# A change to a kernel

A Trainium2 kernel in raw Bass. Each change is traced through the code before it is run; then its result is given, and at the end why.

## The inputs

From the reference program:

~~~python
D_MODEL = 1024
BATCH = 1
SEQ = 512
DEPTH = 1
MLSTM_HEADS = 4
MLSTM_HEAD_DIM = D_MODEL // 8
MLSTM_WIDTH = MLSTM_HEADS * MLSTM_HEAD_DIM
HGRN_HEADS = 4
HGRN_HEAD_DIM = D_MODEL // 8
HGRN_WIDTH = HGRN_HEADS * HGRN_HEAD_DIM
MIX_WIDTH = MLSTM_WIDTH + HGRN_WIDTH
CONV_WIDTH = 4
MLSTM_CHUNK = 64
HGRN_CHUNK = 16
D_FF = ((8 * D_MODEL // 3 + 255) // 256) * 256
FFN_RESIDUAL_WEIGHT = 0.5
EPS = 1e-6
N_MOD = 9
M_NEG = -1e30
PROJ_SPLITS = [MLSTM_WIDTH, MLSTM_WIDTH, MLSTM_WIDTH, MLSTM_WIDTH, 2 * MLSTM_HEADS,
               HGRN_WIDTH, HGRN_WIDTH, HGRN_WIDTH, HGRN_WIDTH]
PROJ_WIDTH = sum(PROJ_SPLITS)
PROJ_IDX = list(np.cumsum(PROJ_SPLITS)[:-1])
DEPTH_2 = 2
GRID_W = 64
N_MIXERS = 2
NA_HEADS = 16
NA_HEAD_DIM = D_MODEL // NA_HEADS
NA_KH = 8
NA_KW = 16
DA_HEADS = 8
DA_HEAD_DIM = D_MODEL // (2 * DA_HEADS)
Q_BLOCK = 128
T5_BUCKETS = 32
T5_MAX_DIST = 128
D_FF_2 = 2816
CONV_WIDTH_2 = 3
PLE_DIM = 256
N_NORMS = 5
N_A_LAYERS = (DEPTH_2 + 1) // 2
def setup_inputs(seed=0):
    out = dict(first_inputs(seed))
    for name, value in second_inputs(seed + 1).items():
        if name != "x":
            out[name + "_2"] = value
    return out
def setup_inputs(seed=0):
    import zlib
    import numpy as np
    out = dict(_drawn_inputs(seed))
    spreads = {}
    factors = {'ffn1_pre_g': 4.535,
     'ffn1_post_g': 5.387,
     'mlstm_conv_b': 37.939,
     'hgrn_norm_g': 13.445,
     'ffn2_pre_g': 4.961,
     'ffn2_post_g': 6.058,
     't5_table_2': 8.0,
     'ffn_conv_b_2': 3.868,
     'mlstm_norm_g': 4.097,
     'da_subln_g_2': 7.377,
     'hgrn_lb_logits': 3.153}
    for name, (base, spread) in spreads.items():
        noise = np.random.default_rng([zlib.crc32(name.encode()), seed]).standard_normal(out[name].shape)
        drawn = base * np.exp(spread * noise) if base else spread * noise
        out[name] = __import__('jax').numpy.asarray(drawn.astype(out[name].dtype))
    for name, factor in factors.items():
        out[name] = (out[name] * factor).astype(out[name].dtype)
    return out
~~~

## The kernel

This version passes the check below. Parts that the changes do not touch are left out, as marked.

~~~python
from contextlib import ExitStack
import numpy as np
import concourse.bass as bass
from concourse import mybir
F32 = mybir.dt.float32
F32R = mybir.dt.float32r
U8 = mybir.dt.uint8
ALU = mybir.AluOpType
ACT = mybir.ActivationFunctionType
P = 128
D = 1024
S = 512
KT = D // P
F = 2816
FT = F // P
UC = 256
UNIT = KT * UC
J = F // UC
TT = S // P
NH = 4
# ... lines 21 to 41 left out
DEFER = (6, 8, 10, 11, 13, 15)
# ... lines 43 to 49 left out
        self.eng, self.sem, self.n = eng, sem, 0
# ... lines 51 to 58 left out
def build(nc, A, out):
    ctx = ExitStack()
    with ctx:
        def sb(name, shape, dt=F32, where=ctx):
            return where.enter_context(nc.sbuf_tensor(name, shape, dt))
        def sem(name):
            return ctx.enter_context(nc.semaphore(name))
# ... lines 66 to 68 left out
        with ExitStack() as c:
            yo_ffn = sb("yo_ffn", [P, KT, S], F32, c)
        with ExitStack() as c:
            ada_y = sb("ada_y", [P, 2, UNIT], F32, c)
        with ExitStack() as c:
            yo_att = sb("yo_att", [P, KT, S], F32, c)
# ... lines 75 to 82 stand in the diff
            t5rows = sb("t5rows", [8, BIAS_ROW], F32, c)
        yl = sb("yl", [P, KT, S], F32R)
        coef = sb("coef", [P, 6, KT])
        lbc = sb("lbc", [P, 4, NH])
        raw = sb("raw", [P, 2, UNIT])
        wh = sb("wh", [P, 4, KT, P], F32R)
        wl = sb("wl", [P, 4, KT, P], F32R)
# ... lines 90 to 99 left out
        lev = sb("lev", [P, 8, P], U8)
# ... lines 101 to 114 left out
        with ExitStack() as c:
            hidh = sb("hidh", [P, FT, S], F32R, c)
            hidl = sb("hidl", [P, FT, S], F32R, c)
        with ExitStack() as c:
            ada_z = sb("ada_z", [P, 11, UNIT], F32, c)
        with ExitStack() as c:
            mqk = sb("mqk", [P, 2 * NH, S], F32, c)
            mv = sb("mv", [P, TT, S], F32, c)
            mo = sb("mo", [P, NH, S], F32, c)
            hq = sb("hq", [P, NH, S], F32, c)
            hk = sb("hk", [P, NH, S], F32, c)
            hf = sb("hf", [P, NH, S], F32, c)
            hv = sb("hv", [P, TT, S], F32, c)
            hg = sb("hg", [P, NH, S], F32, c)
            att = sb("att", [P, 4, S], F32, c)
# ... lines 130 to 157 left out
        with ExitStack() as c:
            pproj = sb("pproj", [P, KT, S], F32, c)
            gh = sb("gh", [P, KT, S], F32R, c)
            gl = sb("gl", [P, KT, S], F32R, c)
        G = [ctx.enter_context(nc.psum_tensor(f"G{i}", [P, S], F32)) for i in range(4)]
        X = [ctx.enter_context(nc.psum_tensor(f"X{i}", [P, S], F32)) for i in range(4)]
        loaded = [sem("loaded0"), sem("loaded1")]
        hi = sem("hi")
        lo = sem("lo")
        done = sem("done")
        gfree = [sem(f"gfree{i}") for i in range(8)]
# ... lines 169 to 203 left out
        yh_ready = sem("yh_ready")
        y_ready = sem("y_ready")
# ... lines 206 to 228 left out
        nd_mm = sem("nd_mm")
        mt_mm = sem("mt_mm")
# ... lines 231 to 242 left out
        o_ready = sem("o_ready")
# ... lines 244 to 269 left out
        p_in = sem("p_in")
        ph_ready = sem("ph_ready")
# ... lines 272 to 277 stand in the diff
        W = {n: A[n][0] for n in ("ffn1_w_gate", "ffn1_w_up", "ffn1_w_down", "w_in", "w_out", "ffn2_w_gate",
                                  "ffn2_w_up", "ffn2_w_down", "na_w_qkv_2", "na_w_o_2", "da_w_qkv_2", "da_w_o_2")}
        def cols(w, c0, n=UC):
            return w[:, bass.ds(c0, n)].rearrange("(k p) n -> p k n", p=P)
        PS = G + X
        units = []
        UB = {}
        BB = {}
        TB = {}
        BANK = []
        ORD = []
        def phase(name, n_units, tiles, banks=None):
            UB[name], BB[name], TB[name] = len(units), 2 * len(units), len(BANK)
            units.extend([(name, i) for i in range(n_units)])
            for i in range(tiles):
                b = banks[i % len(banks)] if banks else (BANK[-1] + 1) % 4 if BANK else 0
                ORD.append(BANK.count(b))
                BANK.append(b)
        N_FFN_U = 2 * J + 4 * len(CHUNKS)
# ... lines 297 to 310 stand in the diff
        GATE = [lambda c: cols(W["ffn1_w_gate"], c), lambda c: cols(W["ffn2_w_gate"], c),
                lambda c: cols(A["ffn_w_in_2"][0], c), lambda c: cols(A["ffn_w_in_2"][1], c)]
        UP = [lambda c: cols(W["ffn1_w_up"], c), lambda c: cols(W["ffn2_w_up"], c),
              lambda c: cols(A["ffn_w_in_2"][0], c + F), lambda c: cols(A["ffn_w_in_2"][1], c + F)]
        DOWN = [W["ffn1_w_down"], W["ffn2_w_down"], A["ffn_w_out_2"][0], A["ffn_w_out_2"][1]]
        MIX = (("hf", 0), ("hq", 0), ("hi", 0), ("q", 0), ("v", 0), ("k", 0), ("if", 0), ("hf", 1), ("hq", 1),
# ... lines 317 to 320 left out
        QKV = [(kind, g) for g in range(4) for kind in range(3)]
# ... lines 322 to 330 left out
        for z, (kind, x) in enumerate(HEADS):
# ... lines 332 to 347 left out
            return [(BB["mix"] + b, *MIX[b // 2], b % 2, mix_tile(b // 2, b % 2)) for b in ended]
# ... lines 349 to 355 left out
        def unit_dma(n):
            name, i = units[n]
            slot = raw[:, n % 2, :]
            full = slot.rearrange("p (k n) -> p k n", n=UC)
# ... lines 360 to 370 left out
            if name == "mixo":
                return full, cols(W["w_out"], i * UC)
            layer = int(name[-1])
            if name.startswith("qkv"):
# ... lines 375 to 398 stand in the diff
                return ada_y[:, i // 4, :]
# ... lines 400 to 402 left out
        def evicted(eng, g):
            eng.wait_ge(gfree[BANK[g]], ORD[g] + 1)
        def all_evicted(eng, end):
            for b in range(4):
                eng.wait_ge(gfree[b], BANK[:end].count(b))
        def bank_free(eng, g):
            if ORD[g]:
                eng.wait_ge(gfree[BANK[g]], ORD[g])
# ... lines 411 to 433 left out
        def qk_place(x):
            i, r = divmod(x, 6)
            tile, lower = (aq, oh) if r < 2 else (ak, ol)
            n = 2 * i + r % 2
            return tile[:, n, :], qkh[:, 4 * (r // 2) + 2 * (i % 2) + r % 2, :], lower[:, n, :]
        def da_v(x):
# ... lines 440 to 445 stand in the diff
            return R[:, :] if x < 2 * NH else B2[:, 0, 0:S]
        WIN = ((0, 192, 0), (64, 256, 192), (192, 256, 192), (320, 192, 448))
# ... lines 448 to 462 left out
        rows_dram = nc.dram_tensor("t5_rows", (8, BIAS_ROW), F32, kind="Internal").ap()
# ... lines 464 to 469 stand in the diff
            ada = A["ada_w"][0].rearrange("(k p) n -> p k n", p=P)
            def load_ahead(i):
                sp.dma_start(ada_place(i).rearrange("p (k n) -> p k n", n=UC), ada[:, :, i * UC:(i + 1) * UC])\
                    .then_inc(ada_in[i], 16)
            def load(n):
                if n >= 2:
                    sp.wait_ge(lo, 2 * (n - 2) + 2)
                if units[n] == ("mix", GATE_UNIT):
                    full = raw[:, n % 2, :].rearrange("p (k n) -> p k n", n=UC)
# ... lines 479 to 484 stand in the diff
            load(1)
# ... lines 486 to 492 left out
            sp.wait_ge(row_mm, 2)
            load_ahead(10)
            sp.wait_ge(msum_ready, ADA_FIRST)
            load_ahead(12)
# ... lines 497 to 507 stand in the diff
                sp.dma_start(out.rearrange("(k p) t -> p k t", p=P)[:, k, :], h[:, k, :]).then_inc(out_sem, 16)
            sp.wait_ge(out_sem, 16 * KT)
        @block.gpsimd
        def _(pool):
# ... lines 512 to 525 left out
            def na_bands():
                pool.wait_ge(rpb_skew_out, 128)
                pool.wait_ge(done, BB["qkv0"])
                for p in range(8):
                    if p >= 2:
                        pool.wait_ge(nbias_ready, p - 1)
                    for m in range(2):
                        src = bass.AP(skew_dram.tensor, skew_dram.offset + (2 * p + m) * 16 * 8 * 480 + 7 * 32,
                                      [[8 * 480, 16], [480 - 32, 8], [1, UC]])
                        pool.dma_start(nhank[:, p % 2, m, :], src).then_inc(nhank_in[p % 2], 16)
                    if p % 2:
                        na_v(p // 2)
            def da_bands():
                pool.wait_ge(rows_skew_out, 16)
                pool.wait_ge(done, BB["qkv1"])
                for x in range(8):
                    if x >= 2:
                        pool.wait_ge(da_m, 8 * (x - 1))
# ... lines 544 to 549 stand in the diff
            for i in range(16, 36):
                if i > 16:
                    pool.wait_ge(msum_ready, ADA_SEQ.index(i - 1) + 1)
                pool.dma_start(ada_c.rearrange("p (k n) -> p k n", n=UC), ada[:, :, i * UC:(i + 1) * UC])\
# ... lines 554 to 560 left out
            for e, norm in enumerate(NORMS):
                if e == 2:
                    pool.wait_ge(rpb_out, 256)
                    for i in range(8):
                        pool.dma_start(skew_dram[:, i, :], rpb_dram.rearrange("h q r c -> (h q) (r c)"))\
                            .then_inc(rpb_skew_out, 16)
# ... lines 567 to 578 stand in the diff
                    da_bands()
        @block.scalar
        def _(act):
            st = Steps(act, act_sem)
            act.dma_start(vec[:, 0:NVEC], A["vecs"]).then_inc(vec_in, 16)
            act.dma_start(small[:, 0:8], A["small"]).then_inc(vec_in, 16)
            for k in range(KT):
                act.dma_start(h[:, k, :], A["xT"][k * P:(k + 1) * P, :]).then_inc(x_in[k], 16)
            act.dma_start(cst[:, :], A["consts"]).then_inc(consts_in, 16)
            act.wait_ge(vec_in, 32)
            nc.scalar.activation(silc[:, 0:KT], vec[:, VOFF["c"]:VOFF["c"] + KT], ACT.Silu).then_inc(setup_act, 1)
            def setup_loads():
                act.wait_ge(done, BB["ffn0"] + GU)
                act.dma_start(levels[:, :, :], A["levels"].rearrange("p (a s) -> p a s", a=2)).then_inc(setup_in, 16)
                act.dma_start(onehot[:, :], A["onehot"]).then_inc(setup_in, 16)
# ... lines 594 to 600 stand in the diff
                act.wait_ge(setup_pe, 3)
                nc.scalar.activation(lamc[:, 0:2], X[0][:, 0:2], ACT.Exp).then_inc(setup_act, 1)
                for i in range(2):
                    st.step(nc.scalar.activation(t5rows[:, i * S:(i + 1) * S], X[2 + i][0:8, :], ACT.Copy, scale=-1.0))
                st.wait()
                act.dma_start(rows_dram, t5rows[:, :]).then_inc(rows_out, 16)
            def split_hi(hh):
                if hh >= NB:
                    return
                n = hh // 2
# ... lines 611 to 622 stand in the diff
                    act.wait_ge(sq_acc, n - 1)
                nc.scalar.activation(C2[:, n % 2, :], src, ACT.Square, scale=1.0 / 32.0).then_inc(sq_ready, 1)
# ... lines 625 to 632 left out
            def root(e):
# ... lines 634 to 639 left out
                    act.wait_ge(ms_ready, POST[e])
                    of = ms[:, :]
# ... lines 642 to 650 stand in the diff
                        act.wait_ge(y_ready, n - 1)
                    st.do(nc.scalar.activation(B2[:, k % 2, 0:S], A2[:, k % 2, :], ACT.Identity,
                                               scale=scale[:, k:k + 1], bias=bias[:, k:k + 1]))
                    nc.scalar.activation(yh[:, k, :], B2[:, k % 2, 0:S], ACT.Copy).then_inc(yh_ready, 1)
# ... lines 655 to 660 left out
            def out_tile(e, k, b, g, yo):
                act.wait_ge(done, b + 1)
                square(e, k, PS[BANK[g]][:, :])
                nc.scalar.activation(yo[:, k, :], PS[BANK[g]][:, :], ACT.Identity, scale=post_scale(e)[:, k:k + 1])\
                    .then_inc(gfree[BANK[g]], 1)
# ... lines 666 to 672 left out
            def turn(n):
# ... lines 674 to 677 left out
                nc.scalar.activation(x, C2[:, 0, :], ACT.Copy).then_inc(h_turned, 1)
            def ffn(f, e):
                b0, g0, conv, hb = BB[f"ffn{f}"], TB[f"ffn{f}"], f >= 2, FT * f
                for j in range(J):
                    for i in range(2):
                        b, g = b0 + 4 * j + i, g0 + 4 * j + i
                        split_hi(b + 4)
                        act.wait_ge(done, b + 1)
                        if not conv:
# ... lines 687 to 691 left out
                            nc.scalar.activation(to, of, ACT.Silu).then_inc(gfree[BANK[g]], 1)
                    for i in range(2):
# ... lines 694 to 697 left out
                        if conv:
# ... lines 699 to 701 left out
                            bias = vec[:, VOFF["fconv_b"] + FT * (f - 2):VOFF["fconv_b"] + FT * (f - 1)]
                            nc.scalar.activation(A2[:, i, :], C2[:, i, :], ACT.Gelu_apprx_tanh,
                                                 bias=bias[:, 2 * j + i:2 * j + i + 1]).then_inc(sg_ready, 1)
                        evicted(act, g)
                        nc.scalar.activation(hidh[:, 2 * j + i, :], A2[:, i, :], ACT.Copy).then_inc(hidh_ready, 1)
                    if f == 1 and 1 <= j < KT + 2:
                        turn(j - 1)
                log_and_exp()
# ... lines 710 to 713 left out
                for s in range(12):
                    for t in range(2):
# ... lines 716 to 726 stand in the diff
                            out_tile(e, 2 * q + t, b, g0 + GU + 2 * q + t, yo_ffn)
                root(e)
                split_hi(b0 + GU + 24 + 3)
            def product(name, e, yo):
                for b in range(8):
# ... lines 732 to 739 stand in the diff
                act.wait_ge(ho_ready, x + 1)
# ... lines 741 to 749 left out
            def head_hi(x, to):
                act.wait_ge(ho2_ready, x + 1)
                nc.scalar.activation(to, A2[:, x % 2, :], ACT.Copy).then_inc(o_hi, 1)
            def mix():
                b0 = BB["mix"]
                def token_rows(dst, half, t, g):
                    to = dst[:, 2 * t:2 * t + 2, half * UC:(half + 1) * UC]
                    nc.scalar.activation(to, PS[BANK[g]][:, :].rearrange("p (a c) -> p a c", a=2), ACT.Copy)\
                        .then_inc(gfree[BANK[g]], 1)
                def log_f(t):
                    act.wait_ge(fg_ready, t + 1)
                    nc.scalar.activation(hf[:, t, :], hf[:, t, :], ACT.Ln).then_inc(ln_ready, 1)
# ... lines 762 to 767 left out
                def block(b, kind, half, t, g):
                    if kind in "qk":
                        act.wait_ge(done, b + 1)
# ... lines 771 to 778 left out
                    act.wait_ge(done, b + 1)
                    if kind in ("v", "hi"):
                        token_rows(mv if kind == "v" else hv, half, t, g)
                        if t:
                            split_hi(b + 3)
# ... lines 784 to 789 stand in the diff
                        if kind == "hg":
                            act.wait_ge(sc_mm, 2 * TT)
                        to = {"hf": hk, "hq": hq}[kind][:, c, :] if kind != "hg" else silu_hg(c)
                        nc.scalar.activation(to, bank[:, :], ACT.Copy).then_inc(gfree[BANK[g]], 1)
# ... lines 794 to 929 left out
            def qk_upper(x):
# ... lines 931 to 933 left out
                tile, upper, _ = qk_place(x)
# ... lines 935 to 986 left out
            def attend_da(e):
# ... lines 988 to 996 left out
                for t in range(34):
# ... lines 998 to 1008 left out
                    if q == 3 and x:
# ... lines 1010 to 1019 stand in the diff
                else:
                    act.wait_ge(ms_ready, POST[e])
                nc.scalar.activation(by_column(B2[:, t % 2, 0:S]), columns_of(h[:, t, :]), ACT.Copy).then_inc(h_back, 1)
            def gate(layer, e):
# ... lines 1024 to 1074 left out
            for layer in range(2):
# ... lines 1076 to 1081 left out
                    y_of_h(e + 2, k, H_BASE[e + 1], yh)
# ... lines 1083 to 1093 stand in the diff
        def _(dve):
            st = Steps(dve, dve_sem)
# ... lines 1096 to 1099 left out
            def setup_one():
                st.do(nc.vector.tensor_tensor(lbc[:, 0, :], lbv[:, 0:4], lbv[:, 4:8], ALU.max))
                st.step(nc.vector.tensor_tensor(lbv[:, 0:4], lbv[:, 0:4], lbc[:, 0, :], ALU.subtract))
                nc.vector.tensor_tensor(lbv[:, 4:8], lbv[:, 4:8], lbc[:, 0, :], ALU.subtract).then_inc(setup_dve, 1)
# ... lines 1104 to 1152 left out
            def split_lo(hh):
                if hh >= NB:
                    return
                dve.wait_ge(hi, hh + 1)
                src, place = half_parts(hh)
                nc.vector.tensor_tensor(place(wl), src, f32(place(wh)), ALU.subtract).then_inc(lo, 1)
# ... lines 1159 to 1185 left out
            def low_of_h(e, k, hi_part, dst):
                dve.wait_ge(yh_ready, KT * PRE[e] + k + 1)
                to, of, upper = dst[:, k, :], h[:, k, :], f32(hi_part[:, k, :])
# ... lines 1189 to 1238 left out
            def post(e, yo, hh=None, behind=None):
                root(e)
                upper, lower = (gh, gl) if e + 1 in (10, 15) else (yh, yl)
                def times_root(k):
                    st.step(nc.vector.tensor_tensor(yo[:, k, :], yo[:, k, :], R[:, :], ALU.mult))
                def add_h(k):
                    st.wait()
                    nc.vector.tensor_tensor(h[:, k, :], h[:, k, :], yo[:, k, :], ALU.add).then_inc(h_ready, 1)
                times_root(0)
                for k in range(KT):
                    add_h(k)
                    if k + 1 < KT:
                        times_root(k + 1)
                    low_of_h(e + 1, k, upper, lower)
                    if k == 0 and hh is not None:
                        split_lo(hh)
                split_lo(behind)
                join_sums(e)
            def ffn(f, e):
                b0, g0, conv, hb = BB[f"ffn{f}"], TB[f"ffn{f}"], f >= 2, FT * f
# ... lines 1259 to 1268 left out
                for j in range(J):
                    for i in range(2):
# ... lines 1271 to 1273 left out
                        if conv:
                            n = FT * (f - 2) + 2 * j + i
                            dve.wait_ge(done, b + 1)
                            nc.vector.tensor_tensor(B2[:, i, step:S + step], PS[BANK[g]][:, :], R[:, :], ALU.mult)\
                                .then_inc(gfree[BANK[g]], 1)
# ... lines 1279 to 1295 left out
                    for i in range(2):
                        b, g = b0 + 4 * j + 2 + i, g0 + 4 * j + 2 + i
                        split_lo(b + 4)
                        dve.wait_ge(done, b + 1)
                        if conv:
                            dve.wait_ge(sg_ready, FT * (f - 2) + 2 * j + i + 1)
                        else:
                            evicted(dve, g0 + 4 * j + i)
                        hid, up = A2[:, i, :], PS[BANK[g]][:, :]
                        if f == 1:
# ... lines 1306 to 1311 stand in the diff
                            weigh(seq)
# ... lines 1313 to 1323 left out
                for s in range(12):
                    for t in range(2):
                        if not (s == 11 and t == 1):
                            split_lo(b0 + GU + 2 * s + t + 4)
                        if f == 0 and s == 6 and t == 1:
# ... lines 1329 to 1338 stand in the diff
                    .then_inc(ho2_ready, 1)
            def head_lo(x, upper, lower):
                dve.wait_ge(o_hi, x + 9)
                nc.vector.tensor_tensor(lower, A2[:, x % 2, :], f32(upper), ALU.subtract).then_inc(o_ready, 1)
# ... lines 1343 to 1346 left out
            def mix():
# ... lines 1348 to 1353 left out
                def conv(b, n, g):
# ... lines 1355 to 1360 left out
                    nc.vector.scalar_tensor_tensor(mqk[:, n, 3:S], bank[:, 0:S - 3], w[:, 0:1], mqk[:, n, 3:S],
                                                   ALU.mult, ALU.add).then_inc(gfree[BANK[g]], 1)
                def block(b, kind, half, t, g):
                    if kind in "qk":
                        conv(b, 2 * half + t + (NH if kind == "k" else 0), g)
                    if kind == "mo":
                        dve.wait_ge(done, b + 1)
# ... lines 1368 to 1388 left out
                def level_sub(x, i):
                    half = 1 << (i - 1)
                    nb = S // (2 * half)
                    src = B2[:, 0 if i <= 7 else 1, 0:S].rearrange("p (b w) -> p b w", w=2 * half)
# ... lines 1393 to 1407 left out
                def level_copy(x, i):
# ... lines 1409 to 1417 left out
                    elif i <= 7:
                        def upper(ap):
# ... lines 1420 to 1440 left out
                def weight_scores(z, x, j):
# ... lines 1442 to 1444 left out
                    if j == 0:
                        dve.wait_ge(nd_mm, z)
                    nc.vector.scalar_tensor_tensor(att[:, j, P * j:S], X[2 + n % 2][:, 0:w], DH ** -0.5,
                                                   C2[:, n % 2, 0:w], ALU.mult, ALU.mult).then_inc(s_ready, 1)
                def finish(z, kind, x, f):
                    o = A2[:, z % 2, :]
                    if kind == "H":
                        if f == 0:
                            level_copy(x, LEVELS)
                        elif f == 1:
# ... lines 1455 to 1460 stand in the diff
                            dve.wait_ge(nd_mm, z + 1)
                            nc.vector.tensor_copy(o, G[2][:, :]).then_inc(ho_ready, 1)
                            dve.wait_ge(em_ready, x + 1)
                            dve.wait_ge(mt_mm, x + 1)
# ... lines 1465 to 1492 left out
                def gate_o(s):
# ... lines 1494 to 1498 left out
                    o, gate = (mo, hf[:, x, :]) if kind == "M" else (hg, silu_hg(x))
# ... lines 1500 to 1712 left out
            def gate(layer, e):
# ... lines 1714 to 1719 stand in the diff
                        dve.wait_ge(h_back, t + 1)
# ... lines 1721 to 1725 left out
                for t in range(KT):
                    g = g0 + t
                    dve.wait_ge(done, b0 + t + 1)
# ... lines 1729 to 1731 left out
                    nc.vector.tensor_tensor(to, of, by, ALU.mult).then_inc(gfree[BANK[g]], 1)
# ... lines 1733 to 1770 left out
            for layer in range(2):
# ... lines 1772 to 1774 left out
                    attend_da(e)
# ... lines 1776 to 1783 stand in the diff
        def _(pe):
# ... lines 1785 to 1824 left out
            def passes(bank, w_h, w_l, xh, xl, first, last, swap=False):
                for i, (w, x) in enumerate(((w_h, xh), (w_l, xh), (w_h, xl))):
                    a, b = (x, w) if swap else (w, x)
                    ins = nc.tensor.matmul(bank, a, b, start=first and i == 0, stop=last and i == 2)
                return ins
            def gemm(b, g, xh, xl, k0=0, kn=KT, k_all=KT, middle=None, at=None):
                s = b % 4
                pe.wait_ge(lo, b + 1)
# ... lines 1833 to 1839 left out
                ins.then_inc(done, 1)
            def opening(b, g, e, count, xh, xl, before=None):
                rounds = KT if count < 4 else KT - 2
                for k in range(rounds):
                    if before is not None:
                        before(k)
                    pe.wait_ge(yh_ready, KT * PRE[e] + k + 1)
                    for i in range(count):
                        if k == 0:
                            pe.wait_ge(lo, b + i + 1)
                            bank_free(pe, g + i)
                        s = (b + i) % 4
                        nc.tensor.matmul(PS[BANK[g + i]][:, :], wh[:, s, k, :], xh[:, k, :], start=k == 0, stop=False)
                        nc.tensor.matmul(PS[BANK[g + i]][:, :], wl[:, s, k, :], xh[:, k, :], start=False, stop=False)
                    pe.wait_ge(y_ready, KT * PRE[e] + k + 1)
                    for i in range(count):
# ... lines 1856 to 1862 stand in the diff
                        s = (b + i) % 4
                        for k in (KT - 2, KT - 1):
                            ins = passes(PS[BANK[g + i]][:, :], wh[:, s, k, :], wl[:, s, k, :], xh[:, k, :],
                                         xl[:, k, :], False, k == KT - 1)
                        ins.then_inc(done, 1)
# ... lines 1868 to 1870 left out
            def token_major_steps(b, g, t, xh, xl):
                n = b // 2
                s = 2 * (n % 2)
                pe.wait_ge(lo, 2 * n + 2)
# ... lines 1875 to 1883 left out
                ins.then_inc(done, 1)
# ... lines 1885 to 1908 left out
                        .then_inc(sq_acc, 1)
# ... lines 1910 to 1915 stand in the diff
                first = 3 if e in DEFER else 4
                opening(b0, g0, e, first, yh, yl, ada_pair if f == 0 else None)
                for x in range(first, GU):
# ... lines 1919 to 1934 left out
            def product(name, e, o_count, xh, xl, first=0):
                pe.wait_ge(o_ready, o_count)
# ... lines 1937 to 1980 left out
                yield from output_steps("mixo", 0, lambda n: o_tile(*O_ORDER[n]), moh, mol,
                                        lambda: pe.wait_ge(s_ready, TT * NH))
            def mix():
                b0, g0 = BB["mix"], TB["mix"]
# ... lines 1985 to 2146 left out
            def na_scores(s):
# ... lines 2148 to 2156 left out
                for i in range(2):
                    qt = 2 * u + i
                    k0, w, _ = WIN[qt]
# ... lines 2160 to 2248 left out
            def attend_da(e):
# ... lines 2250 to 2254 left out
                for t in range(34):
                    x, q = divmod(t, 4)
                    before, behind = da_steps(t)
# ... lines 2258 to 2271 left out
                for _ in side:
# ... lines 2273 to 2295 stand in the diff
                    ada_rows(5 + k // 2)
# ... lines 2297 to 2299 left out
            stat_each(0)
# ... lines 2301 to 2309 stand in the diff
                if layer == 0:
# ... lines 2311 to 2385 left out
~~~

## The check

Each version is built for the chip and then run in the instruction-level simulator with its race detector on. The run must end, and the outputs must be finite and agree with the reference within bounds. A version can fail by a data race, a semaphore race, a deadlock, NaN or inf, wrong values, a read of memory that it has not written, or a refusal by the build. The simulator fills memory that was never written with NaN and refuses most reads of bytes that still belong to an earlier tile.

## Change 1, to the kernel above

~~~diff
--- before.py
+++ after.py
@@ -75,8 +75,6 @@
         yh = sb("yh", [P, KT, S], F32R)
         with ExitStack() as c:
             p32 = sb("p32", [P, 2, S], F32, c)
-            ph = sb("ph", [P, 2, S], F32R, c)
-            pl = sb("pl", [P, 2, S], F32R, c)
         with ExitStack() as c:
             levels = sb("levels", [P, 2, S], F32, c)
             onehot = sb("onehot", [32, BIAS_ROW], F32, c)
@@ -272,6 +270,12 @@
         pl_ready = sem("pl_ready")
         pg_ready = sem("pg_ready")
         proj_mm = sem("proj_mm")
+        lev_ready = sem("lev_ready")
+        pw_in = sem("pw_in")
+        pw_hi = sem("pw_hi")
+        pw_lo = sem("pw_lo")
+        proj_out = sem("proj_out")
+        pproj_in = sem("pproj_in")
         dve_sem = sem("dve_steps")
         act_sem = sem("act_steps")
         out_sem = sem("out_sem")
@@ -297,14 +301,15 @@
         N_FFN_T = 4 * J + 8
         GU = 4 * J
         phase("ffn0", N_FFN_U, N_FFN_T)
+        phase("proj0", 0, 8, (0, 1, 2, 3))
         phase("mix", 17, 33, (0, 1, 2, 3) + 14 * (0, 1) + (0,))
         phase("mixo", 4, 8, (1, 0, 6, 7, 2, 3, 1, 0))
+        phase("proj1", 0, 8, (2, 3, 1, 0))
         phase("ffn1", N_FFN_U, N_FFN_T)
         for layer in range(2):
             phase(f"qkv{layer}", 12, 24, (0, 1, 2, 3) + 10 * (0, 1))
             phase(f"ao{layer}", 4, 8, (0, 1, 4, 5, 2, 3, 0, 1))
             phase(f"ffn{2 + layer}", N_FFN_U, N_FFN_T)
-            phase(f"proj{layer}", 1, 8, (2, 3))
             phase(f"gate{layer}", 4, 8, (0, 1, 2, 3))
         NU = len(units)
         NB = 2 * NU
@@ -375,24 +380,19 @@
                 return full, cols(W[("na", "da")[layer] + "_w_qkv_2"], QKV[i][0] * D + QKV[i][1] * UC)
             if name.startswith("ao"):
                 return full, cols(W[("na", "da")[layer] + "_w_o_2"], i * UC)
-            if name.startswith("gate"):
-                return full, cols(A["ple_w_gate_2"][layer], i * UC)
-            return slot.rearrange("p (k n) -> p k n", n=D), cols(A["ple_w_proj_2"][layer], 0, D)
+            return full, cols(A["ple_w_gate_2"][layer], i * UC)
         def half_parts(hh):
             n, t = divmod(hh, 2)
             name, i = units[n]
             s = hh % 4
             full = raw[:, n % 2, :].rearrange("p (k n) -> p k n", n=UC)
-            if name.startswith("proj"):
-                return raw[:, n % 2, t * D:(t + 1) * D], lambda w: w[:, s, :, :].rearrange("p k c -> p (k c)")
             if name == "mix" and i == GATE_UNIT and t:
                 return full[:, 0:1, 0:4], lambda w: w[:, s, 0:1, 0:4]
             kn = CHUNKS[(i - 2 * J) % 3][1] if name.startswith("ffn") and i >= 2 * J else KT
             return full[:, 0:kn, t * P:(t + 1) * P], lambda w: w[:, s, 0:kn, :]
         def half_free(hh):
             name, i = units[hh // 2]
-            both = name.startswith("proj") or (name.startswith("qkv") and QKV[i][0] == 2) or \
-                (name == "mix" and MIX[i][0] in ("v", "hi"))
+            both = (name.startswith("qkv") and QKV[i][0] == 2) or (name == "mix" and MIX[i][0] in ("v", "hi"))
             return (hh | 1) + 1 if both else hh + 1
         def ada_place(i):
             if i in (0, 4):
@@ -440,6 +440,14 @@
             return x % 4 * P
         def f32(ap):
             return ap.bitcast(F32)
+        def flat(ap):
+            return ap.rearrange("p a s -> p (a s)")
+        PHL = ((hidl[:, 4:6, :], hidl[:, 6:8, :]), (hidh[:, 8:10, :], hidh[:, 10:12, :]))
+        PW = ((flat(mqk[:, 4:8, :]), flat(hidh[:, 0:4, :]), flat(hidl[:, 0:4, :])),
+              (flat(att[:, :, :]), flat(hidl[:, 10:14, :]), flat(hidl[:, 18:22, :])))
+        HALVES = (slice(0, D), slice(D, 2 * D))
+        def pp(layer, t):
+            return (mo, hg)[t // 4][:, t % 4, :] if layer == 0 else (hf, hv)[t // 4][:, t % 4, :]
         def head_bank(x):
             return X[0] if x < 2 * NH else G[3]
         def head_root(x):
@@ -464,6 +472,7 @@
         rows_skew = nc.dram_tensor("t5_skew", (8, P, BIAS_ROW), F32, kind="Internal").ap()
         skew_dram = nc.dram_tensor("rpb_skew", (16 * 16, 8, 15 * 32), F32, kind="Internal").ap()
         rpb_dram = nc.dram_tensor("rpb_rows", (16, 16, 15, 32), F32, kind="Internal").ap()
+        proj_dram = nc.dram_tensor("proj_rows", (2, P, KT, S), F32, kind="Internal").ap()
         block = ctx.enter_context(nc.Block())
         @block.sync
         def _(sp):
@@ -479,6 +488,15 @@
                     sp.dma_start(full[:, :, 32:36], cols(W["w_in"], MIX_COL["if"] + 4, 4)).then_inc(fcols_in, 16)
                 dst, src = unit_dma(n)
                 sp.dma_start(dst, src).then_inc(loaded[n % 2], 16)
+            def load_p(layer):
+                sp.dma_start(p32[:, :, :], A["pT"][layer].rearrange("(k p) t -> p k t", p=P)).then_inc(p_in, 16)
+            def load_pw(layer):
+                sp.dma_start(PW[layer][0].rearrange("p (k n) -> p k n", n=D), cols(A["ple_w_proj_2"][layer], 0, D))\
+                    .then_inc(pw_in, 16)
+            def store_proj(layer):
+                for t in range(KT):
+                    evicted(sp, TB[f"proj{layer}"] + t)
+                    sp.dma_start(proj_dram[layer, :, t, :], pp(layer, t)).then_inc(proj_out, 16)
             for i in (0, 4):
                 load_ahead(i)
             load(0)
@@ -497,11 +515,27 @@
             sp.wait_ge(row_mm, 3)
             load_ahead(14)
             for n in range(4, NU):
+                if n == UB["ffn0"] + 2 * J + 10:
+                    sp.wait_ge(lev_ready, 1)
+                    load_p(0)
+                if n == UB["mixo"] + 2:
+                    sp.wait_ge(done, BB["mixo"])
+                    load_p(1)
+                if n == UB["mix"] + 1:
+                    sp.wait_ge(done, BB["ffn0"] + GU + 20)
+                    load_pw(0)
+                if n == UB["ffn1"]:
+                    sp.wait_ge(nd_mm, 8)
+                    load_pw(1)
+                if n == UB["mix"] + 4:
+                    store_proj(0)
+                if n == UB["ffn1"] + 4:
+                    store_proj(1)
                 for layer in range(2):
-                    if n == UB[f"ffn{2 + layer}"] + 2 * J + 4:
-                        sp.wait_ge(done, BB[f"ffn{2 + layer}"] + GU)
-                        sp.dma_start(p32[:, :, :], A["pT"][layer].rearrange("(k p) t -> p k t", p=P))\
-                            .then_inc(p_in, 16)
+                    if n == UB[f"gate{layer}"] + 1:
+                        sp.wait_ge(done, BB[f"ffn{2 + layer}"] + GU + 20)
+                        sp.wait_ge(proj_out, 16 * KT * (layer + 1))
+                        sp.dma_start(pproj[:, :, :], proj_dram[layer]).then_inc(pproj_in, 16)
                 load(n)
             for k in range(KT):
                 sp.wait_ge(h_ready, H_END - KT + k + 1)
@@ -544,6 +578,18 @@
                     src = bass.AP(rows_skew.tensor, rows_skew.offset + x * P * BIAS_ROW + P - 1,
                                   [[BIAS_ROW - 1, P], [1, NAB]])
                     pool.dma_start(dbias[:, x % 2, :], src).then_inc(dbias_in[x % 2], 16)
+            def p_lower(layer):
+                pool.wait_ge(ph_ready, layer + 1)
+                ph, pl = PHL[layer]
+                nc.gpsimd.tensor_tensor(flat(pl), flat(p32[:, :, :]), f32(flat(ph)), ALU.subtract)\
+                    .then_inc(pl_ready, 1)
+            def pw_lower(layer):
+                if layer:
+                    pool.wait_ge(mt_mm, NH)
+                src, upper, lower = PW[layer]
+                for i, c in enumerate(HALVES):
+                    pool.wait_ge(pw_hi, 2 * layer + i + 1)
+                    nc.gpsimd.tensor_tensor(lower[:, c], src[:, c], f32(upper[:, c]), ALU.subtract).then_inc(pw_lo, 1)
             ada = A["ada_w"][0].rearrange("(k p) n -> p k n", p=P)
             pool.wait_ge(sq_acc, KT)
             pool.wait_ge(y_ready, KT)
@@ -567,12 +613,16 @@
                     pool.wait_ge(rows_out, 16)
                     pool.dma_start(rows_skew, rows_dram.rearrange("h (a s) -> h a s", a=1)
                                    .broadcast_to([8, P, BIAS_ROW])).then_inc(rows_skew_out, 16)
+                    p_lower(0)
+                    pw_lower(0)
                 if e == 3:
                     for n in range(NH * TT):
                         pool.wait_ge(wexp, n + 1)
                         w = C2[:, n % 2, 0:P]
                         nc.gpsimd.affine_select(out=w, in_=w, compare_op=ALU.is_ge, fill=0.0, base=0,
                                                 pattern=[[1, P]], channel_multiplier=-1).then_inc(wdiag, 1)
+                    p_lower(1)
+                    pw_lower(1)
                 if e == 7:
                     na_bands()
                 if e == 12:
@@ -594,7 +644,8 @@
                 act.dma_start(t5[:, 0:8], A["t5_table_2"]).then_inc(setup_in, 16)
             def setup():
                 act.wait_ge(setup_in, 48)
-                nc.scalar.activation(lev[:, :, :].rearrange("p (a l) s -> p a (l s)", a=2), levels[:, :, :], ACT.Copy)
+                nc.scalar.activation(lev[:, :, :].rearrange("p (a l) s -> p a (l s)", a=2), levels[:, :, :], ACT.Copy)\
+                    .then_inc(lev_ready, 1)
                 act.wait_ge(setup_dve, 1)
                 lbv = vec[:, VOFF["lb"]:VOFF["lb"] + 8]
                 nc.scalar.activation(lbv, lbv, ACT.Exp).then_inc(setup_act, 1)
@@ -611,12 +662,25 @@
                 act.wait_ge(loaded[n % 2], 16 * (n // 2 + 1))
                 if units[n] == ("mix", GATE_UNIT):
                     act.wait_ge(fcols_in, 16)
-                if hh >= 4 and units[hh // 2 - 2][0].startswith("proj"):
-                    act.wait_ge(proj_mm, KT * (int(units[hh // 2 - 2][0][-1]) + 1))
-                elif hh >= 4:
+                if hh >= 4:
                     act.wait_ge(done, half_free(hh - 4))
                 src, place = half_parts(hh)
                 nc.scalar.activation(place(wh), src, ACT.Copy).then_inc(hi, 1)
+            def p_upper(layer):
+                act.wait_ge(p_in, 16 * (layer + 1))
+                if layer:
+                    act.wait_ge(nd_mm, 2 * NH)
+                else:
+                    act.wait_ge(done, BB["ffn0"] + GU + 20)
+                nc.scalar.activation(flat(PHL[layer][0]), flat(p32[:, :, :]), ACT.Copy).then_inc(ph_ready, 1)
+            def pw_upper(layer, i):
+                act.wait_ge(pw_in, 16 * (layer + 1))
+                src, upper, _ = PW[layer]
+                nc.scalar.activation(upper[:, HALVES[i]], src[:, HALVES[i]], ACT.Copy).then_inc(pw_hi, 1)
+            def proj_tile(layer, t):
+                g = TB[f"proj{layer}"] + t
+                act.wait_ge(proj_mm, KT * layer + t + 1)
+                nc.scalar.activation(pp(layer, t), PS[BANK[g]][:, :], ACT.Copy).then_inc(gfree[BANK[g]], 1)
             def square(e, k, src):
                 n = SQ[e] + k
                 if n >= 2:
@@ -642,9 +706,13 @@
                 rsqrt(to, of, lamc[:, 5:6] if e in LATE else lamc[:, 4:5]).then_inc(rstd_ready, 1)
             def pre_bias(e, first=None):
                 if e:
+                    for t in range(2):
+                        proj_tile(e // 2 - 1, t)
                     root(e)
                 scale, bias = pre_scale(e)
                 for k in range(KT) if first is None else first:
+                    if e and 1 <= k < 7:
+                        proj_tile(e // 2 - 1, k + 1)
                     n = KT * PRE[e] + k
                     act.wait_ge(t_ready, KT * (e // 2) + k + 1)
                     if k >= 2:
@@ -716,11 +784,14 @@
                         b = b0 + GU + 2 * s + t
                         q, ch = divmod(s, 3)
                         last = s == 11 and t == 1
+                        if f == 0 and s == 10:
+                            if t == 0:
+                                p_upper(0)
+                            else:
+                                pw_upper(0, 0)
+                                pw_upper(0, 1)
                         if not last:
                             split_hi(b + 4)
-                        if conv and s == 6 and t == 0:
-                            act.wait_ge(p_in, 16 * (f - 1))
-                            nc.scalar.activation(ph[:, :, :], p32[:, :, :], ACT.Copy).then_inc(ph_ready, 1)
                         if f == 0 and s == 6 and t == 0:
                             setup()
                         if ch == 2:
@@ -732,8 +803,14 @@
                     if b < 4:
                         split_hi(BB[name] + b + 4)
                     out_tile(e, b, BB[name] + b, TB[name] + b, yo)
+                    if name == "mixo" and b == 3:
+                        p_upper(1)
                     if 4 <= b < 7:
                         split_hi(BB[name] + b + 4)
+                    if name == "mixo" and b in (4, 5):
+                        if b == 4:
+                            act.wait_ge(o_ready, 2 * NH)
+                        pw_upper(1, b - 4)
                 root(e)
                 split_hi(BB[name] + 7 + 4)
             def head_square(x):
@@ -784,6 +861,7 @@
                             split_hi(b + 4)
                         return
                     if kind == "if":
+                        act.wait_ge(proj_out, 16 * KT)
                         nc.scalar.activation(mo[0:4, 0, :], bank[0:4, :], ACT.Copy)
                         nc.scalar.activation(mo[0:4, 1, :], bank[32:36, :], ACT.Copy).then_inc(gfree[BANK[g]], 1)
                     else:
@@ -1010,10 +1088,6 @@
                         head_rsqrt(8 + x - 1)
                 head_norm(15)
                 head_hi(15, oh[:, 7, :])
-            def proj_tile(layer, t):
-                g = TB[f"proj{layer}"] + t
-                act.wait_ge(proj_mm, KT * layer + t + 1)
-                nc.scalar.activation(pproj[:, t, :], PS[BANK[g]][:, :], ACT.Copy).then_inc(gfree[BANK[g]], 1)
             def turn_back(e, t):
                 if t > 1:
                     act.wait_ge(h_ready, H_BASE[e] + t - 1)
@@ -1083,11 +1157,6 @@
                 ffn(2 + layer, e + 3)
                 for k in range(KT):
                     y_of_h(e + 4, k, H_BASE[e + 3], gh)
-                    if k < 4:
-                        proj_tile(layer, 2 * k)
-                        proj_tile(layer, 2 * k + 1)
-                    if k >= KT - 2:
-                        split_hi(BB[f"proj{layer}"] + k - 2)
                 gate(layer, e + 4)
                 e += 5
         @block.vector
@@ -1306,6 +1375,8 @@
                             hid, up = columns_of(hid), by_column(up)
                         nc.vector.tensor_tensor(hid, hid, up, ALU.mult).then_inc(gfree[BANK[g]], 1)
                         dve.wait_ge(hidh_ready, hb + 2 * j + i + 1)
+                        if f == 1 and 2 * j + i == 2:
+                            dve.wait_ge(proj_out, 2 * 16 * KT)
                         nc.vector.tensor_tensor(hidl[:, 2 * j + i, :], A2[:, i, :], f32(hidh[:, 2 * j + i, :]),
                                                 ALU.subtract).then_inc(hid_ready, 1)
                         if f == 0 and j < 10 and (i == 0 or j < 4):
@@ -1329,10 +1400,6 @@
                             setup_two()
                         if s % 3 == 2:
                             sum_tile(e + 1, 2 * (s // 3) + t, TB[f"ffn{f}"] + GU + 2 * (s // 3) + t, yo_ffn)
-                        if conv and s == 6 and t == 0:
-                            dve.wait_ge(ph_ready, f - 1)
-                            nc.vector.tensor_tensor(pl[:, :, :], p32[:, :, :], f32(ph[:, :, :]), ALU.subtract)\
-                                .then_inc(pl_ready, 1)
             def head_gain(x, gain, to):
                 dve.wait_ge(hr_ready, x + 1)
                 nc.vector.scalar_tensor_tensor(to, A2[:, x % 2, :], gain, head_root(x), ALU.mult, ALU.mult)\
@@ -1455,6 +1522,8 @@
                             dve.wait_ge(nd_mm, z + 1)
                             nc.vector.tensor_copy(o, G[2][:, :]).then_inc(ho_ready, 1)
                         elif f == 3:
+                            if z == 0:
+                                dve.wait_ge(proj_out, 16 * KT)
                             head_gain(z, vec[:, VOFF["hnorm"] + x:VOFF["hnorm"] + x + 1], hg[:, x, :])
                     else:
                         if f == 0:
@@ -1714,6 +1783,8 @@
                 b0, g0 = BB[f"gate{layer}"], TB[f"gate{layer}"]
                 def add_gate(t):
                     dve.wait_ge(pg_ready, KT * layer + t + 1)
+                    if t == 0:
+                        dve.wait_ge(pproj_in, 16 * (layer + 1))
                     st.do(nc.vector.tensor_tensor(A2[:, t % 2, :], A2[:, t % 2, :], pproj[:, t, :], ALU.mult))
                     old = h[:, t, :]
                     if layer == 0:
@@ -1776,8 +1847,7 @@
                 product(f"ao{layer}", e + 1, yo_att)
                 post(e + 1, yo_att, behind=BB[f"ffn{2 + layer}"] + 3)
                 ffn(2 + layer, e + 2)
-                post(e + 3, yo_ffn, BB[f"proj{layer}"] + 3, BB[f"proj{layer}"] + 4)
-                split_lo(BB[f"proj{layer}"] + 5)
+                post(e + 3, yo_ffn, behind=BB[f"gate{layer}"] + 3)
                 gate(layer, e + 4)
                 e += 5
         @block.tensor
@@ -1856,7 +1926,7 @@
                         ins = nc.tensor.matmul(PS[BANK[g + i]][:, :], wh[:, (b + i) % 4, k, :], xl[:, k, :],
                                                start=False, stop=k == KT - 1)
                         if k == KT - 1:
-                            ins.then_inc(done, 3 if before is not None and e in DEFER and i == 0 else 1)
+                            ins.then_inc(done, 1)
                 if count == 4:
                     pe.wait_ge(y_ready, KT * PRE[e] + KT)
                     for i in range(count):
@@ -1910,6 +1980,17 @@
             def stat_late(e):
                 pe.wait_ge(sq_acc, SQ[e] + KT)
                 nc.tensor.matmul(X[0][:, :], ones[:, :], acc[:, :], start=True, stop=True).then_inc(stat_mm, 1)
+            def proj(layer):
+                g0, (_, upper, lower), (ph, pl) = TB[f"proj{layer}"], PW[layer], PHL[layer]
+                pe.wait_ge(pl_ready, layer + 1)
+                pe.wait_ge(pw_lo, 2 * (layer + 1))
+                for t in range(KT):
+                    bank_free(pe, g0 + t)
+                    for k in range(2):
+                        c = slice(k * D + t * P, k * D + (t + 1) * P)
+                        ins = passes(PS[BANK[g0 + t]][:, :], upper[:, c], lower[:, c], ph[:, k, :], pl[:, k, :],
+                                     k == 0, k == 1)
+                    ins.then_inc(proj_mm, 1)
             def ffn(f, e):
                 b0, g0 = BB[f"ffn{f}"], TB[f"ffn{f}"]
                 seq = ADA_FIRST
@@ -2273,23 +2354,8 @@
                     pass
             def gate(layer, e):
                 b0, g0 = BB[f"gate{layer}"], TB[f"gate{layer}"]
-                bp, gp = BB[f"proj{layer}"], TB[f"proj{layer}"]
-                s = bp % 4
-                def proj(t):
-                    bank_free(pe, gp + t)
-                    for k in range(2):
-                        ins = passes(PS[BANK[gp + t]][:, :], wh[:, s + k, t, :], wl[:, s + k, t, :], ph[:, k, :],
-                                     pl[:, k, :], k == 0, k == 1)
-                    ins.then_inc(proj_mm, 1)
-                def two_tiles(k):
-                    if k == 0:
-                        pe.wait_ge(lo, bp + 2)
-                        pe.wait_ge(pl_ready, layer + 1)
-                    if k < 4:
-                        proj(2 * k)
-                        proj(2 * k + 1)
-                opening(b0, g0, e, 2, gh, gl, two_tiles)
-                for x in range(2, KT):
+                opening(b0, g0, e, 3, gh, gl)
+                for x in range(3, KT):
                     gemm(b0 + x, g0 + x, gh, gl)
             def ada_pair(k):
                 if k in (1, 2, 4):
@@ -2301,9 +2367,11 @@
             modulate(0)
             modulate(1)
             ffn(0, 0)
+            proj(0)
             pe.wait_ge(consts_in, 16)
             mix()
             product("mixo", 3, 8, moh, mol, 4)
+            proj(1)
             ffn(1, 4)
             e = 6
             for layer in range(2):
~~~

### Trace

1. The diff, hunk by hunk.
- `ph`, `pl` lose their SBUF tensors; `p32` stays. New semaphores `lev_ready`, `pw_in`, `pw_hi`, `pw_lo`, `proj_out`, `pproj_in`.
- Phases `proj0`, `proj1` have 0 units and 8 tiles, before `mix` and before `ffn1`. The weight unit leaves `unit_dma`, `half_parts`, `half_free`.
- Views `PHL`, `PW`, `pp` over `hidh`/`hidl`/`mqk`/`att`/`mo`/`hg`/`hf`/`hv`; DRAM `proj_dram`.
- sync: `load_p`, `load_pw`, `store_proj`, `pproj` reload. gpsimd: `p_lower`, `pw_lower`. scalar: `lev_ready`, `p_upper`, `pw_upper`, `proj_tile` in `pre_bias`, a wait at `"if"`.
- vector: `proj_out` waits, `pproj_in` wait, `pl` removed, new `behind`. tensor: `proj(layer)`, `done` by 1, gate opening of 3.

2. Addresses. Each `with ExitStack()` frees its space, so `p32`, `levels` and `yl` start together; `p32` equals `levels` (4 KiB) and `yl[:, 0:2]`. In 2 KiB tiles, `hidh` is 0..21 and `hidl` 22..43. `mqk` is 0..7, `mv` 8..11, `mo` 12..15, `hq` 16..19, `hk` 20..23, `hf` 24..27, `hv` 28..31, `hg` 32..35, `att` 36..39. Peak space does not grow.

3. Layer 0 operands. `PHL[0]` is tiles 26..29, `PW[0]` is source 4..7, upper 0..3, lower 22..25. No two overlap. Are the hidden tiles still read? `done >= BB+GU+20` covers s = 0..9, and s = 9 is chunk 0 of the last column group. `CHUNKS` is hidden, but 22 tiles in three chunks of at most 8 make chunk 0 at least 6 long, and the shape fits 8, 8, 6. Tiles 0..7 of `hidh` and `hidl` are then free; `load_pw(0)` and `p_upper(0)` both wait for that value.

4. `p32` over `levels`: `load_p(0)` waits `lev_ready` 1, fired by the copy that reads `levels`. The gate/up matmuls that read `yl` ended before `levels` was loaded (`done, BB["ffn0"] + GU`). `onehot` and `t5rows` lie beyond the 4 KiB.

5. Can `yl` be rewritten while gpsimd reads `p32`? `pre_bias(2)` first waits `proj_mm` 1; the tensor engine gives it after `pl_ready` 1. `yh_ready` follows in scalar order, and the lower half of y follows `yh_ready`. For layer 1, `pre_bias(4)` waits `proj_mm` 9 behind `pl_ready` 2. Closed for the printed writers.

6. Waiting cycles in ffn0. At s=6,t=0 scalar has split half GU+16, so setup needs nothing behind `load_p(0)`. At s=10,t=0 `p_upper(0)` needs unit 2J+10's preceding load, already passed because half GU+23 was split. At t=1 `pw_upper` needs sync to finish `load(mix+0)`, whose `lo` value is BB(mix)-2, halves through GU+21; those were split. `done` GU+20 needs only s<=9. No cycle.

7. The gpsimd stream: lines 561 to 579 form the whole norm loop, so nothing else follows in an iteration. `p_lower(0)` follows `rows_out`, fired in setup. At e == 3, `p_lower(1)` waits for scalar's b == 3, and scalar waits on nothing later from gpsimd before that; `wdiag` is finished earlier. The ada loop ahead of it depends on hidden weighing lines.

8. Suspicion: `proj` has 8 tiles on 4 banks. Scalar evicts tiles 0 and 1, then `root(e)`. Tensor stops at tile 6 until tile 2 is evicted after root. If the norm's matmul stood after `proj`, both would wait for ever. For layer 1 the calls were `product("mixo")` then `ffn(1, 4)`; `ffn` runs from `seq = ADA_FIRST` straight to `opening`, and neither prints a statistic before the first `yh_ready` wait. The statistic for e = 4 must lie in `product`, ahead of `proj(1)`. For e = 2 it may be in the hidden end of `ffn` or start of `mix`; the printed lines do not show it. Once root passes, k = 1..6 evicts tiles 2..7, eight in all.

9. Banks: `proj0` is 0..3 twice; `mix` then waits on each through `bank_free`. `proj1` takes 2,3,1,0 after mixo's 2,3,1,0 and ends in 0, so ffn1 still starts in bank 1. Counts come from `BANK`, so `ORD` follows.

10. `pp(0)` in `mo`, `hg`: written after `proj_mm`, hence after the last ffn0 matmul (the Trainium skill states in its TensorE page that matmuls complete in program order). Sync stores after `evicted`. `"if"` overwrites `mo` after `proj_out` 128; `head_gain` waits 128 before `hg`. All eight DMAs give exactly 128, and `store_proj(1)` comes after scalar passed its wait, so layer 1 cannot fill the first count. The first mix tile touches `hk`, outside `pp(0)`.

11. Layer 1 places: `PHL[1]` is tiles 8..11 (`mv`), after `nd_mm` 8. Source `att` is loaded after `nd_mm` 8. Upper `hg` is written after `o_ready` 8. Lower 40..43 waits `mt_mm` and `pw_hi`. Is `moh`/`mol` underneath? Their addresses are left out. `pp(1)` uses `hf`, `hv`; by then mixo's first four tiles are done, which needs all gated heads, so gating reads are over.

12. `load_p(1)` waits `done >= BB["mixo"]`, all mix products of `yl`. Scalar needs unit mixo+2 only in `product` b = 0, so no cycle. `load_pw(1)` before unit ffn1+0 needs `lo` through mixo+1; scalar reaches b = 4 with mixo+3 already split. Free of a cycle.

13. ffn1: `hidl` index 2 is tile 24, the first byte of `hf`; vector waits 256 there. Indices 0, 1 are outside `pp(1)`. Beside `evicted`, `store_proj(1)` needs only `load(ffn1+3)`, i.e. `lo` BB+4, reached before j = 1 writes. Other operands were consumed by `proj(1)` before ffn1's products.

14. `pproj` reload waits `done` GU+20 and `proj_out`. If the block starts with `hidh`, it is tiles 0..7, freed as in step 3. `add_gate` waits `pproj_in` 16, then 32, before its first read.

15. Gate openings: ffn splits high halves through GU+27, the gate's 0..3; vector's go through 26, then `behind` gives 27. Previously these four numbers were the projection's two halves and the gate's 0 and 1. Count 3 runs all KT rounds and increments `done` once per tile; the former 3 covered the removed two proj halves, so counts agree.

16. Operands: `upper[:, c]` is [128,128] F32R, `k*D + t*128` matches the loaded layout. gpsimd touches SBUF only, with plain subtracts; its inputs are ordered by semaphores. Scalar evicts PSUM, as gpsimd and DMA cannot.

17. Weighing: no printed line leads to a failure. The riskiest new access is the layer 1 reuse of mixer buffers, closed in print by `nd_mm`, `o_ready` and `mt_mm`; the residual risk is hidden aliases and the e = 2 statistic. The forecast is a pass.

Verdict before the run: it passes the check (chance of passing: 77 in 100).

### Result

The version passed the check.

## Why change 1 passed

A near version failed with a data race:

~~~text
RaceCondition: Single-core race (core 0)
WRITE(yl) without proper synchronization with prior op READ(ph) which is PE instruction #1741, but this WRITE is only synchronized with PE instructions through #1721.
Prior Instruction I-11167 :  PE Matmult out=[dt.float32@G3_set:[[512, 128], [1, 512]]] in=[dt.float32r@ph_set:[[1024, 128], [1, 512]], dt.float32r@hidl_set+896:[[11264, 128], [1, 128]]] start_tensor_calc=False stop_tensor_calc=False tile_size=(128, 128) tile_position=(0, 0) 
[cut]
~~~

From that version to this one (the hunks that bear on the fault; 3 others are left out):

~~~diff
--- before.py
+++ after.py
@@ -76,6 +76,4 @@
         with ExitStack() as c:
             p32 = sb("p32", [P, 2, S], F32, c)
-            ph = sb("ph", [P, 2, S], F32R, c)
-            pl = sb("pl", [P, 2, S], F32R, c)
         with ExitStack() as c:
             levels = sb("levels", [P, 2, S], F32, c)
@@ -445,9 +443,10 @@
         def flat(ap):
             return ap.rearrange("p a s -> p (a s)")
+        PHL = ((hidl[:, 4:6, :], hidl[:, 6:8, :]), (hidh[:, 8:10, :], hidh[:, 10:12, :]))
         PW = ((flat(mqk[:, 4:8, :]), flat(hidh[:, 0:4, :]), flat(hidl[:, 0:4, :])),
               (flat(att[:, :, :]), flat(hidl[:, 10:14, :]), flat(hidl[:, 18:22, :])))
         HALVES = (slice(0, D), slice(D, 2 * D))
         def pp(layer, t):
-            return (mo, hg)[t // 4][:, t % 4, :] if layer == 0 else (mv, mo)[t // 4][:, t % 4, :]
+            return (mo, hg)[t // 4][:, t % 4, :] if layer == 0 else (hf, hv)[t // 4][:, t % 4, :]
         def head_bank(x):
             return X[0] if x < 2 * NH else G[3]
@@ -582,7 +581,6 @@
             def p_lower(layer):
                 pool.wait_ge(ph_ready, layer + 1)
-                if layer:
-                    pool.wait_ge(proj_mm, KT)
-                nc.gpsimd.tensor_tensor(flat(pl[:, :, :]), flat(p32[:, :, :]), f32(flat(ph[:, :, :])), ALU.subtract)\
+                ph, pl = PHL[layer]
+                nc.gpsimd.tensor_tensor(flat(pl), flat(p32[:, :, :]), f32(flat(ph)), ALU.subtract)\
                     .then_inc(pl_ready, 1)
             def pw_lower(layer):
@@ -672,6 +670,8 @@
                 act.wait_ge(p_in, 16 * (layer + 1))
                 if layer:
-                    act.wait_ge(proj_mm, KT)
-                nc.scalar.activation(flat(ph[:, :, :]), flat(p32[:, :, :]), ACT.Copy).then_inc(ph_ready, 1)
+                    act.wait_ge(nd_mm, 2 * NH)
+                else:
+                    act.wait_ge(done, BB["ffn0"] + GU + 20)
+                nc.scalar.activation(flat(PHL[layer][0]), flat(p32[:, :, :]), ACT.Copy).then_inc(ph_ready, 1)
             def pw_upper(layer, i):
                 act.wait_ge(pw_in, 16 * (layer + 1))
@@ -1982,5 +1982,5 @@
                 nc.tensor.matmul(X[0][:, :], ones[:, :], acc[:, :], start=True, stop=True).then_inc(stat_mm, 1)
             def proj(layer):
-                g0, (_, upper, lower) = TB[f"proj{layer}"], PW[layer]
+                g0, (_, upper, lower), (ph, pl) = TB[f"proj{layer}"], PW[layer], PHL[layer]
                 pe.wait_ge(pl_ready, layer + 1)
                 pe.wait_ge(pw_lo, 2 * (layer + 1))
~~~

The weakest place was the memory under `yl`. In the near version `p32`, `ph` and `pl` (4 KiB each) lay in that order under it, so `ph[:, 0, :]` was the same bytes as `yl[:, 2, :]`. `pre_bias` for e = 2 waits only for projection tile k + 1. At k = 2 it has waited for `proj_mm` 4, while later tiles still read `ph`.

The message fits. `hidl_set+896` with `G3` is layer 0, k = 0, t = 7, the second pass, which is the last read of `ph[:, 0, :]`. At six matmuls a tile, if only matmuls are numbered there, #1741 puts the end of tile 3 at #1721, exactly where the WRITE(yl) was synchronized. The writer is likely the vector write of `yl` at k = 2.

The passing version drops `ph` and `pl` and puts them in `PHL`: `hidl[:, 4:6, :]`, `hidl[:, 6:8, :]` for layer 0. Of the three, only `p32` is still under `yl`. Its readers are the copy in `p_upper` and the subtraction in `p_lower`, and the latter fires `pl_ready`. `proj` waits `pl_ready` before its first matmul, so the first `proj_mm` already follows both. The rule comes from the message and the code: a write over aliased bytes must be ordered after the last read, and a count for an early tile does not give that.

On a chip. No chip run of this version is shown, and a pass in the simulator leaves that open.

The trace in hindsight. The forecast was right. Step 5 decided it: `p32` is read before `proj_mm` 1, and step 2's overlap of `p32` with `yl[:, 0:2]` is correct. It did not ask what per-tile eviction would do to operands read by all eight tiles; in this version the move to `PHL`, with layer 1's `pp` in `hf` and `hv`, makes that harmless, and step 17 ranked the layer 1 buffers as riskiest instead. Step 3 guessed the chunk shape 8, 8, 6. Step 8 left the e = 2 statistic open. Steps 7, 11 and 14 rested in part on left-out lines. For this simulated run, the pass settles the doubts about the statistic's place, the chunk limits and the `moh`/`mol` aliases.

To carry over. When a projection's results are evicted tile by tile between writes to a buffer that shares its memory, find the last matmul that reads each overlaid operand and compare it with the count the writer has waited for.
